# A change to a kernel

A Trainium2 kernel in raw Bass. Each change is traced through the code before it is run; then its result is given, and at the end why.

## The inputs

From the reference program:

~~~python
D_MODEL = 1024
BATCH = 1
SEQ = 256
DEPTH = 1
DN_HEADS = 8
DN_HEAD_DIM = 128
DN_WIDTH = DN_HEADS * DN_HEAD_DIM
DN_CONV = 4
DN_CHUNK = 64
MOBA_HEADS = 8
MOBA_HEAD_DIM = 128
MOBA_WIDTH = MOBA_HEADS * MOBA_HEAD_DIM
MOBA_BLOCK = 256
MOBA_TOPK = 3
MOBA_QCHUNK = 16
REL_BUCKETS = 32
REL_MAX_DIST = 2048
N_BRANCH = 2
SPLITS = (3 * DN_WIDTH, DN_WIDTH, DN_HEADS, DN_HEADS, 3 * MOBA_WIDTH, MOBA_WIDTH, N_BRANCH * D_MODEL)
D_IN_PROJ = sum(SPLITS)
NORM_EPS = 1e-6
NEG_INF = -1e30
kernel_name = 'hybrid_deltanet_moba_block'
_drawn_inputs = setup_inputs
def setup_inputs(seed: int = 0) -> dict:
    key = jax.random.key(seed)
    ks = jax.random.split(key, 12)
    f32 = jnp.float32
    x = jax.random.normal(ks[0], (BATCH, SEQ, D_MODEL), f32)
    norm_pre_w = 1.0 + 0.1 * jax.random.normal(ks[1], (D_MODEL,), f32)
    w_in = jax.random.normal(ks[2], (D_MODEL, D_IN_PROJ), f32) * D_MODEL ** -0.5
    b_gate = 0.1 * jax.random.normal(ks[3], (N_BRANCH * D_MODEL,), f32)
    conv_w = jax.random.normal(ks[4], (DN_CONV, 3 * DN_WIDTH), f32) * DN_CONV ** -0.5
    dn_a_log = jnp.log(jax.random.uniform(ks[5], (DN_HEADS,), f32, minval=1.0, maxval=16.0))
    dt = jnp.exp(jax.random.uniform(ks[6], (DN_HEADS,), f32, minval=math.log(1e-3), maxval=math.log(1e-1)))
    dn_dt_bias = dt + jnp.log(-jnp.expm1(-dt))
    dn_onorm_w = 1.0 + 0.1 * jax.random.normal(ks[7], (DN_HEAD_DIM,), f32)
    rel_bias = 0.5 * jax.random.normal(ks[8], (REL_BUCKETS, MOBA_HEADS), f32)
    w_branch = jax.random.normal(ks[9], (N_BRANCH, DN_WIDTH, D_MODEL), f32) * DN_WIDTH ** -0.5
    w_out = jax.random.normal(ks[10], (D_MODEL, D_MODEL), f32) * D_MODEL ** -0.5
    norm_post_w = 1.0 + 0.1 * jax.random.normal(ks[11], (D_MODEL,), f32)
    return {'x': x, 'norm_pre_w': norm_pre_w, 'w_in': w_in, 'b_gate': b_gate, 'conv_w': conv_w,
            'dn_a_log': dn_a_log, 'dn_dt_bias': dn_dt_bias, 'dn_onorm_w': dn_onorm_w,
            'rel_bias': rel_bias, 'w_branch': w_branch, 'w_out': w_out, 'norm_post_w': norm_post_w}
def setup_inputs(seed=0):
    import zlib
    import numpy as np
    out = dict(_drawn_inputs(seed))
    spreads = {}
    factors = {}
    for name, (base, spread) in spreads.items():
        noise = np.random.default_rng([zlib.crc32(name.encode()), seed]).standard_normal(out[name].shape)
        drawn = base * np.exp(spread * noise) if base else spread * noise
        out[name] = __import__('jax').numpy.asarray(drawn.astype(out[name].dtype))
    for name, factor in factors.items():
        out[name] = (out[name] * factor).astype(out[name].dtype)
    return out
~~~

## The kernel

This version passes the check below. Parts that the changes do not touch are left out, as marked.

~~~python
from contextlib import ExitStack
import numpy as np
import concourse.bass as bass
from concourse import mybir
F32 = mybir.dt.float32
F32R = mybir.dt.float32r
ALU = mybir.AluOpType
ACT = mybir.ActivationFunctionType
AX_X = mybir.AxisListType.X
P = 128
HALF = P // 2
D = 1024
SEQ = 256
NC = SEQ // P
KT = D // P
HEADS = 8
EPS = 1e-6
NEG_INF = -1e30
BUCKETS, MAX_DIST = 32, 2048
SCALE = float(P) ** -0.5
CONV = 4
BLK = 32
NBLK = P // BLK
SLOTS = 4
LEAD = 2
WARM = 8
FIRST = "KVKKKVKKKKVVVVVV"
K_TILES = [n for n, kind in enumerate(FIRST) if kind == "K"]
V_TILES = [n for n, kind in enumerate(FIRST) if kind == "V"]
EARLY = 12
GATES_A = len(FIRST)
HEAD0 = GATES_A + EARLY
PER_HEAD = 6
GATES_B = HEAD0 + HEADS * PER_HEAD
BRANCH0 = GATES_B + 2 * KT - EARLY
# ... lines 36 to 54 left out
def shape_constants():
# ... lines 56 to 60 left out
    half = BUCKETS // 2
    far = np.maximum(dist, 1).astype(np.float32)
    large = half + (np.log(far / np.float32(half)) / np.float32(np.log(MAX_DIST / half))
                    * np.float32(BUCKETS - half)).astype(np.int32)
    bucket = np.where(dist < half, np.maximum(dist, 0), np.minimum(large, BUCKETS - 1))
# ... lines 66 to 70 left out
def build(nc, x, norm_pre_w, w_in, b_gate, conv_w, dn_a_log, dn_dt_bias, dn_onorm_w, rel_bias, w_branch, w_out,
          norm_post_w, consts, onehot, out):
    with ExitStack() as ctx:
        def sb(name, shape, dt=F32):
            return ctx.enter_context(nc.sbuf_tensor(name, shape, dt))
        def sem(name):
            return ctx.enter_context(nc.semaphore(name))
        banks = ctx.enter_context(nc.psum_tensor("banks", [P, 8 * 512], F32))
        bank = [banks[:, 512 * i:512 * i + 512] for i in range(8)]
        bA, bB, bC, bD, bE, bF = bank[2:]
        raw = sb("raw", [P, SLOTS, D])
        w_hi = sb("w_hi", [P, SLOTS, D], F32R)
        w_lo = sb("w_lo", [P, SLOTS, D], F32R)
# ... lines 84 to 87 left out
        vec = sb("vec", [P, ROWS])
        vec_half = sb("vec_half", [P, ROWS])
        won = sb("won", [P, 1])
        wbd = sb("wbd", [P, KT, 2 * HEADS])
        wbd2 = sb("wbd2", [P, KT, 4 * HEADS], F32R)
# ... lines 93 to 100 stand in the diff
        gt = sb("gt", [P, 12, NC, HEADS])
        tab = sb("tab", [P, 11, HEADS])
        ng = sb("ng", [P, NC, HEADS])
        grow = sb("grow", [HEADS, SEQ])
        ssqk = sb("ssqk", [P, NC, HEADS])
        tk = sb("tk", [P, 2, NC, HEADS])
        power = sb("power", [P, 2, NC, 2])
        acc = sb("acc", [P, 2, SEQ])
        tacc = sb("tacc", [P, 2, SEQ])
        kT_all = sb("kT_all", [P, HEADS, SEQ])
        k0_all = sb("k0_all", [P, HEADS, P])
        act = sb("act", [P, 2, 2, SEQ])
        bT = sb("bT", [P, 2, SEQ])
        tz = sb("tz", [P, 2, SEQ])
        gza = sb("gza", [P, 2, SEQ])
        gzb = sb("gzb", [P, SEQ])
        th_a = sb("th_a", [P, KT, SEQ])
        late = EARLY - KT
        th_E = sb("th_E", [P, late + HEADS, SEQ])
# ... lines 120 to 126 left out
        junk = sb("junk", [P, 512])
        so = sb("so", [P, 8])
        lac = sb("lac", [P, 2, 2, P])
        sc = sb("sc", [P, BIAS_W])
# ... lines 131 to 138 stand in the diff
        def two(start):
            return sub[:, start:start + 256].rearrange("p (c n) -> p c n", c=NC)
        u2, xl, oo, on = [two(0), two(256)], two(512), two(768), two(1024)
        v0, v0d, s1, r1, qs, v1 = (sub[:, 1280 + P * i:1280 + P * i + P] for i in range(6))
        th_b = th_E[:, 0:KT, :]
        E_all = th_E[:, late:late + HEADS, :].rearrange("p h (c n) -> p h c n", c=NC)
        E_flat = th_E[:, late:late + HEADS, :].rearrange("p h n -> p (h n)")
        la_all = xin[:].rearrange("p c n -> p (c n)").rearrange("p (h c n) -> p h c n", h=HEADS, c=NC)
        climbing = xin[:].rearrange("p c n -> p (c n)").rearrange("p (h n) -> p h n", h=HEADS)
# ... lines 148 to 153 stand in the diff
        flat_bias = bias[:].rearrange("p h n -> p (h n)")
        bias_rows = nc.dram_tensor("bias_rows", [HEADS, BIAS_W], F32, kind="Internal").ap()
        g_rows = nc.dram_tensor("g_rows", [HEADS, SEQ], F32, kind="Internal").ap()
        m_blocks = nc.dram_tensor("m_blocks", [HEADS * NC, NBLK, BLK, BLK], F32, kind="Internal").ap()
# ... lines 158 to 164 left out
        def one(a):
            return a.rearrange("p (a n) -> p a n", a=1)
        def chunks(a):
            return a.rearrange("p (c n) -> p c n", c=NC)
        def lo_done(n):
            return 2 if isinstance(n, int) and n == 0 else n + 3
# ... lines 171 to 185 left out
        s_bT = sem("s_bT")
# ... lines 187 to 204 left out
        s_gate_th = sem("s_gate_th")
# ... lines 206 to 211 left out
        s_gz = sem("s_gz")
# ... lines 213 to 215 left out
        s_hi = sem("s_hi")
# ... lines 217 to 225 left out
        s_lo = sem("s_lo")
        s_m2 = sem("s_m2")
        s_m32 = sem("s_m32")
        s_m_hi = sem("s_m_hi")
# ... lines 230 to 264 left out
        s_raw = [sem(f"s_raw{i}") for i in range(SLOTS)]
# ... lines 266 to 283 left out
        s_tile = sem("s_tile")
        s_turned = sem("s_turned")
        s_tz = sem("s_tz")
# ... lines 287 to 301 left out
        s_ya32 = sem("s_ya32")
        s_yb32 = sem("s_yb32")
        s_yhi_a = sem("s_yhi_a")
        s_yhi_b = sem("s_yhi_b")
# ... lines 306 to 311 stand in the diff
            for c in range(NC):
                sp.dma_start(xin[:, c, :], x[0, c * P:(c + 1) * P, :]).then_inc(s_x_in[c], 16)
            sp.dma_start(cst[:, 0:P], consts[:, 0:P]).then_inc(s_ident, 16)
            sp.dma_start(rows[0:R_GATE, :], conv_w.rearrange("k (t p) -> (k t) p", p=P)).then_inc(s_rows, 16)
# ... lines 316 to 318 left out
            def load(n, t, src):
                if t % 2 == 0 and not (isinstance(n, int) and n < SLOTS):
                    sp.wait_ge(s_lo, n)
                slot = t % SLOTS
                sp.dma_start(raw[:, slot, :].rearrange("p (k n) -> p k n", k=src.shape[1]), src).then_inc(s_raw[slot], 16)
# ... lines 324 to 342 left out
            for g in range(EARLY):
                load(GATES_A + g, GATES_A + g, w_tile(COL_GATE + P * g))
            for h in range(HEADS):
                for t in range(PER_HEAD):
                    n = HEAD0 + PER_HEAD * h + t
                    load(n, n, w_tile(HEAD_COLS[t] + P * h))
            for g in range(EARLY, 2 * KT):
                load(GATES_B + g - EARLY, GATES_B + g - EARLY, w_tile(COL_GATE + P * g))
            with sp.Fori(0, KT // 2) as i:
                for t in range(4):
                    load(BRANCH0 + i * 4 + t, t, w_branch[1 - t % 2][:, bass.ds((i * 2 + t // 2) * P, P)]
# ... lines 354 to 356 left out
            for k in range(KT):
# ... lines 358 to 367 left out
        def _(pool):
# ... lines 369 to 410 left out
            def mask_decay(half):
                pool.wait_ge((s_E_in, s_E_in2)[half], 16)
                part = E_all[:, 4 * half:4 * half + 4].rearrange("p h c n -> p (h c) n")
# ... lines 414 to 416 left out
            def store_blocks(half):
                pool.wait_ge(s_la, 8 * half + 8)
                for b in range(NBLK):
                    part = slice(BLK * b, BLK * b + BLK)
# ... lines 421 to 485 left out
            for b in range(NBLK):
                part = slice(BLK * b, BLK * b + BLK)
# ... lines 488 to 531 left out
        def _(sa):
            ac = nc.scalar.activation
# ... lines 534 to 541 left out
            ac(flat_bias[:, D:D + D // 2], xin[:, 1, 0:D // 2], ACT.Square,
               accum_out=tiny[:, 1:2]).then_inc(s_pre_sq[1], 1)
            sa.wait_ge(s_pre_r, 3)
            ac(xn[:, 0, :], xin[:, 0, :], ACT.Copy, scale=tiny[:, 2:3]).then_inc(s_pre_x[0], 1)
            sa.wait_ge(s_vec, 2)
            split_hi(0, 0, 1)
            for k in range(KT):
                sa.wait_ge(s_hT, k + 1)
                ac(h_hi[:, k, :], bank[k][:, 0:SEQ], ACT.Copy, scale=vec[:, R_PRE + k:R_PRE + k + 1]).then_inc(s_h_hi, 1)
            split_hi(1, 1, 1)
            sa.wait_ge(s_bd_w, 16)
            nc.scalar.copy(wbd2[:, :, 0:2 * HEADS], wbd[:]).then_inc(s_bd_hi, 1)
            def gates(S):
                if S == 7:
                    sa.wait_ge(s_bd, 1)
                    ac(gt[:, 0], bd[:, :, 0:HEADS], ACT.Tanh, scale=0.5).then_inc(s_ga, 1)
                    sa.wait_ge(s_gv, 2)
                    ac(gt[:, 2], gt[:, 1], ACT.Abs).then_inc(s_ga, 1)
                    sa.wait_ge(s_ga, 2)
                    ac(gt[:, 3], gt[:, 2], ACT.Exp, scale=-1.0).then_inc(s_ga, 1)
                    sa.wait_ge(s_small, 32)
                    ac(tiny[:, 16:24], alog[:], ACT.Exp).then_inc(s_ga, 1)
                    sa.wait_ge(s_gs, 1)
                    ac(gt[:, 5], gt[:, 4], ACT.Ln).then_inc(s_ga, 1)
                elif S == 13:
                    sa.wait_ge(s_gc, 3)
                    ac(tab[:, 7, :], tab[:, 5, :], ACT.Exp).then_inc(s_tab, 1)
                    ac(tab[:, 8, :], gt[:, 9, 0], ACT.Exp).then_inc(s_tab, 1)
            def decay(i):
                h, c = i // NC, i % NC
                sa.wait_ge(s_Em, h // 4 + 1)
                ac(E_all[:, h, c, :], E_all[:, h, c, :], ACT.Exp, bias=ng[:, c, h:h + 1]).then_inc(s_E, 1)
            def key_front(j, s):
                a = j % 2
                if s == 0:
                    sa.wait_ge(s_tile, K_TILES[j] + 1)
                    if j >= 2:
                        sa.wait_ge(s_kact, j - 1)
                    ac(acc[:, a, :], bank[a][:, 0:SEQ], ACT.Copy, scale=tap(CONV - 1, 1, j)).then_inc(s_tap0, 1)
                elif s == 2:
                    sa.wait_ge(s_tap, 3 * j + 3)
                    ac(tacc[:, a, :], acc[:, a, :], ACT.Tanh, scale=0.5).then_inc(s_tanh, 1)
            def key_tokens(j):
                sa.wait_ge(s_kt_p, j + 1)
                ps = bD[:, 0:256]
                for c in range(NC):
                    if j or c:
                        sa.wait_ge(s_ksq, 2 * j + c)
                    ac(junk[:, 0:P], ps[:, P * c:P * c + P], ACT.Square,
                       accum_out=ssqk[:, c, j:j + 1]).then_inc(s_ksq, 1)
                nc.scalar.copy(k0_all[:, j, :], ps[:, 0:P]).then_inc(s_k0, 1)
            def value_front(i):
                group, c = i // NC, i % NC
# ... lines 595 to 606 stand in the diff
                t, ps = s // 3 - 1, bank[n % 2][:, 0:SEQ]
# ... lines 608 to 630 stand in the diff
                    sa.wait_ge(s_v_p, g + 1)
                    sa.wait_ge(s_vn, HEADS // 2)
                    if g >= 2:
                        sa.wait_ge(s_r1, g - 1)
                    for c in range(NC):
                        ac(vb[:, c, :], bA[:, P * c:P * c + P], ACT.Copy, scale=tab[:, 2 + c, g:g + 1]).then_inc(s_vb, 1)
# ... lines 637 to 639 left out
                    for c in range(NC):
                        if g or c:
                            sa.wait_ge(s_qsq, 2 * g + c)
                        ac(junk[:, P:2 * P], bB[:, P * c:P * c + P], ACT.Square,
                           accum_out=ssq[:, c:c + 1]).then_inc(s_qsq, 1)
                elif s == 17:
                    sa.wait_ge(s_nmx, g + 1)
                    ac(sc[:, 0:256], sc[:, 0:256], ACT.Exp, bias=mx[:, 2:3], accum_out=mx[:, 4:5]).then_inc(s_pexp, 1)
                    ac(sc[:, 256:384], sc[:, 256:384], ACT.Exp, bias=mx[:, 3:4],
                       accum_out=mx[:, 5:6]).then_inc(s_pexp, 1)
                elif s == 19:
                    sa.wait_ge(s_rsum, g + 1)
                    ac(sc[:, 0:256], sc[:, 0:256], ACT.Copy, scale=mx[:, 6:7]).then_inc(s_pn, 1)
                    ac(sc[:, 256:384], sc[:, 256:384], ACT.Copy, scale=mx[:, 7:8]).then_inc(s_pn, 1)
                elif s == 22:
                    sa.wait_ge(s_pt_p, g + 1)
                    nc.scalar.copy(pt[:], bB[:, 0:BIAS_W]).then_inc(s_pt, 1)
                elif s == 26:
                    sa.wait_ge(s_yb32, g + 1)
                    nc.scalar.copy(y_hi[:, 1, g:g + 1, :], one(y32[:, 1, :])).then_inc(s_yhi_b, 1)
            def stage_w(g, s):
                if s == 1:
                    sa.wait_ge(s_v0_p, g + 1)
                    ac(v0d, bE[:, 0:P], ACT.Copy, scale=tab[:, 6, g:g + 1]).then_inc(s_v0, 1)
                    ac(v0, bE[:, 0:P], ACT.Copy, scale=tab[:, 0, g:g + 1]).then_inc(s_v0, 1)
                elif s == 3:
                    sa.wait_ge(s_s1_p, g + 1)
                    nc.scalar.copy(s1, bE[:, 0:P]).then_inc(s_s1, 1)
                elif s == 4:
# ... lines 669 to 671 left out
                    ac(junk[:, 256:384], oo[:, 0, :], ACT.Square, scale=P ** -0.5, accum_out=so[:, 0:1]).then_inc(s_so, 1)
                elif s == 5:
                    sa.wait_ge(s_qs_p, g + 1)
                    ac(qs, bF[:, P:2 * P], ACT.Copy, scale=tab[:, 7, g:g + 1]).then_inc(s_qs, 1)
                elif s == 8:
                    sa.wait_ge(s_v1_p, g + 1)
                    ac(v1, bE[:, 0:P], ACT.Copy, scale=tab[:, 1, g:g + 1]).then_inc(s_v1, 1)
                elif s == 11:
                    sa.wait_ge(s_oo, 2 * g + 2)
                    sa.wait_ge(s_so, 2 * g + 1)
                    ac(junk[:, 256:384], oo[:, 1, :], ACT.Square, scale=P ** -0.5,
                       accum_out=so[:, 1:2]).then_inc(s_so, 1)
                elif s == 13:
                    sa.wait_ge(s_f, 2 * g + 2)
                    for c in range(NC):
                        ac(on[:, c, :], oo[:, c, :], ACT.Copy, scale=so[:, 6 + c:7 + c]).then_inc(s_on, 1)
                elif s == 15:
                    sa.wait_ge(s_ya32, g + 1)
                    nc.scalar.copy(y_hi[:, 0, g:g + 1, :], one(y32[:, 0, :])).then_inc(s_yhi_a, 1)
            for S in range(3 * BRANCH0):
                n, part = S // 3, S % 3
                gates(S)
                for j in range(HEADS):
                    key_front(j, S - 3 * K_TILES[j] - 3)
# ... lines 696 to 704 left out
                for g in range(HEADS):
                    stage_w(g, S - W0 - UW_STRIDE * g)
                    stage_a(g, S - A0 - A_STRIDE * g)
                    if 3 <= S - A0 - A_STRIDE * g < 3 + A_STRIDE:
# ... lines 709 to 723 stand in the diff
                        nc.scalar.copy(m_hi[:, bass.ds(d, 1), :], m32.rearrange("p (a n) -> p a n", a=1)).then_inc(s_m_hi, 1)
            for k in range(KT - LEAD):
                split_hi(OUT0 + k + LEAD, k + LEAD, (OUT0 + k + LEAD) // SLOTS + 1)
            for b in range(2 * NC):
                sa.wait_ge(s_o_p, b + 1)
                ac(squares, bank[2 + b], ACT.Square, scale=D ** -0.5,
# ... lines 730 to 732 left out
        def _(ve):
            v = nc.vector
            def split_lo(n, t):
                ve.wait_ge(s_hi, n + 1)
                if not (isinstance(n, int) and n < SLOTS):
                    ve.wait_ge(s_tile, n - SLOTS + 1)
                cols = slice(0, D)
                v.tensor_tensor(w_lo[:, t % SLOTS, cols], raw[:, t % SLOTS, cols],
                                w_hi[:, t % SLOTS, cols].bitcast(F32), ALU.subtract).then_inc(s_lo, 1)
            v.memset(acc[:, 0, :], 0.0).then_inc(s_zero, 1)
            ve.wait_ge(s_x_in[1], 16)
            v.tensor_tensor_reduce(flat_bias[:, D + D // 2:2 * D], xin[:, 1, D // 2:],
                                   xin[:, 1, D // 2:], 1.0, 0.0, ALU.mult, ALU.add, tiny[:, 4:5]).then_inc(s_pre_sq[1], 1)
            ve.wait_ge(s_vec_p, 1)
            v.tensor_copy(vec[:], bank[7][:, 0:ROWS]).then_inc(s_vec, 1)
            ve.wait_ge(s_vec, 1)
            v.tensor_scalar(vec_half[:], vec[:], 0.5, None, ALU.mult).then_inc(s_vec, 1)
            ve.wait_ge(s_pre_r, 5)
            v.tensor_scalar(xn[:, 1, :], xin[:, 1, :], tiny[:, 3:4], None, ALU.mult).then_inc(s_pre_x[1], 1)
            def first_lo(n, half, signal):
                cols = slice(D // 2 * half, D // 2 * half + D // 2)
                ve.wait_ge(s_hi, n + 1)
                v.tensor_tensor(w_lo[:, n, cols], raw[:, n, cols], w_hi[:, n, cols].bitcast(F32),
                                ALU.subtract).then_inc(signal, 1)
            first_lo(0, 0, s_lo)
            for k in range(KT):
                ve.wait_ge(s_h_hi, k + 1)
                v.scalar_tensor_tensor(out=h_lo[:, k, :], in0=bank[k][:, 0:SEQ], scalar=vec[:, R_PRE + k:R_PRE + k + 1],
                                       in1=h_hi[:, k, :].bitcast(F32), op0=ALU.mult, op1=ALU.subtract).then_inc(s_h_lo, 1)
            ve.wait_ge(s_lo, 2)
            first_lo(1, 0, s_lo)
            first_lo(1, 1, s_lo)
# ... lines 765 to 767 left out
            v.tensor_scalar(won[:], vec[:, R_ON:R_ON + 1], -0.5, None, ALU.mult).then_inc(s_vec, 1)
            def gates(S):
                if S == 5:
                    ve.wait_ge(s_bd_m, 1)
                    v.tensor_copy(bd_T, bA[0:4 * HEADS, 0:SEQ]).then_inc(s_bd_t, 1)
# ... lines 773 to 805 left out
            def key_front(j, s):
# ... lines 807 to 812 left out
                elif s == 3:
                    ve.wait_ge(s_tanh, j + 1)
                    v.scalar_tensor_tensor(out=kT_all[:, j, :], in0=tacc[:, a, :], scalar=1.0, in1=acc[:, a, :],
                                           op0=ALU.add, op1=ALU.mult).then_inc(s_kact, 1)
            def similarity(j):
# ... lines 818 to 823 left out
                for c in range(NC):
                    ps = (bA, bC)[j % 2][:, P * c:P * c + P]
                    v.scalar_tensor_tensor(out=la_all[:, j, c, :], in0=ps, scalar=tab[:, c, j:j + 1],
                                           in1=E_all[:, j, c, :], op0=ALU.mult, op1=ALU.mult).then_inc(s_la, 1)
            def blocks(start, size):
                return sub[:, start:start + 2 * 528].rearrange("p (b x) -> p b x", b=2)[:, :, 0:size]
            def substitution(i):
                if i == 0:
# ... lines 832 to 839 left out
                    v.tensor_tensor(share, pairs[:, :, :, 1, 0:16], above.to_broadcast([P, 2, 7, 16]),
                                    ALU.mult).then_inc(s_mdiag, 1)
                    ve.wait_ge(s_mdiag, 2)
                    v.tensor_tensor(pairs[:, :, :, 0, 0:16], pairs[:, :, :, 0, 0:16], share, ALU.add).then_inc(s_mdiag, 1)
# ... lines 844 to 859 left out
                v.tensor_tensor(term, solved.to_broadcast(shape), rows_m.to_broadcast(shape), ALU.mult).then_inc(s_sub, 1)
                ve.wait_ge(s_sub, 2 * i + 1)
                v.tensor_reduce(t0.rearrange("p m k -> p k m")[:, low:low + count, m:m + cols], term, AX_X,
                                ALU.add).then_inc(s_sub, 1)
            def front(h, s):
                n = HEAD0 + PER_HEAD * h + s // 3 - 1
                t, ps = s // 3 - 1, bank[n % 2]
                if t < 2 and s % 3 < 2:
                    base = 24 + 6 * h + 3 * t
                    if s % 3 == 0:
                        ve.wait_ge(s_tap0, HEADS + 2 * h + t + 1)
                    conv(ps, t, 2 * t, h, base, ((1, 2), (3,))[s % 3])
                elif s == 9:
                    ve.wait_ge(s_tanh, HEADS + h + 1)
                    if h >= 2:
                        ve.wait_ge(s_A_p, h - 1)
# ... lines 876 to 885 stand in the diff
                    ve.wait_ge(s_A_p, g + 1)
                    if g >= 2:
                        ve.wait_ge(s_o1_p, g - 1)
                    v.tensor_tensor(at, chunks(bA[:, 0:256]), E_all[:, g], ALU.mult).then_inc(s_A, 1)
                elif s == 15:
# ... lines 891 to 895 left out
                    v.scalar_tensor_tensor(out=sc[:, 0:256], in0=bC[:, 0:256], scalar=SCALE, in1=bias[:, g, :],
                                           op0=ALU.mult, op1=ALU.add).then_inc(s_sc, 1)
                    v.scalar_tensor_tensor(out=sc[:, 256:384], in0=bC[:, 256:384], scalar=SCALE, in1=bias[:, g, P:2 * P],
                                           op0=ALU.mult, op1=ALU.add).then_inc(s_sc, 1)
# ... lines 900 to 904 left out
                    v.tensor_scalar(mx[:, 2:4], mx[:, 0:2], -1.0, None, ALU.mult).then_inc(s_nmx, 1)
# ... lines 906 to 908 left out
                elif s == 25:
                    ve.wait_ge(s_pv_p, g + 1)
                    ve.wait_ge(s_gz, 2 * g + 2)
                    if g:
                        ve.wait_ge(s_ylo_b, g)
                    v.scalar_tensor_tensor(out=y32[:, 1, :], in0=bA[:, 0:SEQ], scalar=0.5, in1=gzb[:],
                                           op0=ALU.mult, op1=ALU.mult).then_inc(s_yb32, 1)
                elif s == 27:
                    ve.wait_ge(s_yhi_b, g + 1)
                    v.tensor_tensor(y_lo[:, 1, g:g + 1, :], one(y32[:, 1, :]),
                                    y_hi[:, 1, g:g + 1, :].bitcast(F32), ALU.subtract).then_inc(s_ylo_b, 1)
# ... lines 920 to 957 left out
            def stage_w(g, s):
# ... lines 959 to 961 left out
                elif s == 5:
                    ve.wait_ge(s_ks_p, g + 1)
                    ve.wait_ge(s_vb, 2 * g + 2)
                    v.scalar_tensor_tensor(out=r1, in0=bE[:, 0:P], scalar=tab[:, 7, g:g + 1], in1=vb2[:, g % 2, 1, :],
                                           op0=ALU.mult, op1=ALU.add).then_inc(s_r1, 1)
                elif s == 10:
                    ve.wait_ge(s_o1_p, g + 1)
                    ve.wait_ge(s_qs, g + 1)
                    v.tensor_tensor(oo[:, 1, :], bF[:, 0:P], qs, ALU.add).then_inc(s_oo, 1)
                elif s == 14:
# ... lines 972 to 974 left out
                    ve.wait_ge(s_gz, 2 * g + 1)
                    v.scalar_tensor_tensor(out=y32[:, 0, :], in0=bF[:, 0:SEQ], scalar=won[:], in1=gza[:, g % 2, :],
                                           op0=ALU.mult, op1=ALU.mult).then_inc(s_ya32, 1)
                elif s == 16:
                    ve.wait_ge(s_yhi_a, g + 1)
                    v.tensor_tensor(y_lo[:, 0, g:g + 1, :], one(y32[:, 0, :]),
                                    y_hi[:, 0, g:g + 1, :].bitcast(F32), ALU.subtract).then_inc(s_ylo_a, 1)
            for S in range(3 * BRANCH0):
                n, part = S // 3, S % 3
                gates(S)
                for j in range(HEADS):
                    key_front(j, S - 3 * K_TILES[j] - 3)
# ... lines 987 to 990 left out
                    stage_u(g, S - U0 - UW_STRIDE * g)
                    stage_a(g, S - A0 - A_STRIDE * g)
                    if 3 <= S - A0 - A_STRIDE * g < 3 + A_STRIDE:
                        front(g, S - A0 - A_STRIDE * g)
# ... lines 995 to 1013 stand in the diff
                        v.tensor_tensor(m32, m2[:, 0, :], m2[:, 1, :], ALU.add).then_inc(s_m32, 1)
                        ve.wait_ge(s_m_hi, d + 2)
                        v.tensor_tensor(m_lo[:, bass.ds(d, 1), :], one(m32), m_hi[:, bass.ds(d, 1), :].bitcast(F32),
                                        ALU.subtract).then_inc(s_m_lo, 1)
            for k in range(KT - LEAD):
                split_lo(OUT0 + k + LEAD, k + LEAD)
            ve.wait_ge(s_post, 16)
            for c in range(NC):
                for e in range(2):
                    cols = slice(512 * e, 512 * e + 512)
                    ve.wait_ge(s_o_sq, 2 * c + e + 1)
                    v.tensor_tensor(res[:, c, cols], bank[2 + 2 * c + e], post[:, cols], ALU.mult).then_inc(s_o_w, 1)
                ve.wait_ge(s_o_w, 2 * c + 2)
                ve.wait_ge(s_o_r, c + 1)
                ve.wait_ge(s_raw[c], 16 * (TILES // SLOTS + 1))
                for e in range(2):
                    cols = slice(512 * e, 512 * e + 512)
                    v.scalar_tensor_tensor(out=res[:, c, cols], in0=res[:, c, cols], scalar=tiny[:, 30 + c:31 + c],
                                           in1=raw[:, c, cols], op0=ALU.mult, op1=ALU.add).then_inc(s_o_f, 1)
        @block.tensor
        def _(pe):
            mm = nc.tensor.matmul
            tp = nc.tensor.transpose
            pe.wait_ge(s_zero, 1)
            for n in range(WARM):
                if n == WARM - 3:
                    pe.wait_ge(s_rows, 64)
                    pe.wait_ge(s_ident, 16)
                    tp(bank[7][:, 0:ROWS], rows[0:ROWS, :], ident[0:ROWS, 0:ROWS]).then_inc(s_vec_p, 1)
                mm(bank[6][:, 0:SEQ], acc[:, 0, 0:P], acc[:, 0, :], start=True, stop=True)
            for c in range(NC):
                pe.wait_ge(s_pre_x[c], 1)
            for k in range(KT):
                if k == 7:
                    pe.wait_ge(s_vec, 1)
                for c in range(NC):
                    last = tp(bank[k][:, P * c:P * c + P], xn[:, c, P * k:P * k + P], ident)
                last.then_inc(s_hT, 1)
            def gates(S):
                if S == 4:
                    pe.wait_ge(s_bd_s, 1)
                    pe.wait_ge(s_h_lo, KT)
                    for k in range(KT):
                        for h_part in (h_hi, h_lo):
                            last = mm(bA[0:4 * HEADS, 0:SEQ], wbd2[:, k, :], h_part[:, k, :],
                                      start=k == 0 and h_part is h_hi, stop=k == KT - 1 and h_part is h_lo)
                    last.then_inc(s_bd_m, 1)
                elif S == 6:
                    pe.wait_ge(s_bd_t, 1)
                    for c in range(NC):
                        last = tp(bA[:, 256 + 4 * HEADS * c:256 + 4 * HEADS * (c + 1)], bd_T[:, P * c:P * c + P],
                                  ident[0:4 * HEADS, 0:4 * HEADS])
                    last.then_inc(s_bd_p, 1)
                    pe.wait_ge(s_hot, 32)
                    pe.wait_ge(s_relb, 1)
                    mm(bB[0:HEADS, 0:BIAS_W], relb[:], hot, start=True, stop=True).then_inc(s_bias_p, 1)
                elif S == 12:
# ... lines 1071 to 1073 left out
                    for c in range(NC):
                        mm(bB[0:HEADS, P * c:P * c + P], tab[:, 9 + c, :], tri, start=True, stop=True)
                    mm(bA[:, 0:16], tri, tab[:, 9:11, :], start=True, stop=True)
                    mm(bA[:, 16:32], ones, tab[:, 9:11, :], start=True, stop=True).then_inc(s_gc_p, 1)
            def third(n, t, part, right_hi, right_lo, first_tile=False, out_bank=None):
                ps = bank[t % 2 if out_bank is None else out_bank][:, 0:SEQ]
                slot = t % SLOTS
                if part == 0:
                    pe.wait_ge(s_hi, n + 1)
                    pe.wait_ge(s_lo, lo_done(n) if not isinstance(n, int) or n != 1 else 3)
                elif isinstance(n, int) and n == 1:
                    pe.wait_ge(s_lo, 4)
                for i in range(8 * part, 8 * part + 8):
                    k, which = i // 3, i % 3
                    if first_tile and which == 0:
                        pe.wait_ge(s_h_lo, max(k, 1) + 1)
                    w = (w_lo if which == 2 else w_hi)[:, slot, P * k:P * k + P]
                    r = (right_lo if which == 1 else right_hi)[:, k, :]
# ... lines 1092 to 1097 stand in the diff
                if part == 0:
                    pe.wait_ge(s_hi, n + 1)
                    pe.wait_ge(s_lo, lo_done(n))
                for m in range(4 * part, 4 * part + 4):
                    kk, c, which = m // 6, m // 3 % 2, m % 3
                    if group == 1 and q == 0 and m == 3:
                        pe.wait_ge(s_vtok, 1)
                    left = (h_lo if which == 2 else h_hi)[:, 2 * q + kk, P * c:P * c + P]
                    right = (w_lo if which == 1 else w_hi)[:, slot, 512 * kk:512 * kk + 512]
                    last = mm(((bE, bF), (bB, bE))[group][c], left, right, start=q == 0 and kk == 0 and which == 0,
                              stop=q == 3 and kk == 1 and which == 2)
                    if q == 3 and kk == 1 and which == 2 and c == 0:
                        last.then_inc(s_vg_p, 1)
                if part == 2:
                    last.then_inc(s_tile, 1)
                    if q == 3:
                        pe.wait_ge(s_tile, n + 1)
                        pe.sem_inc(s_vg_p, 1)
            def bank_free(n):
                if n < GATES_A:
                    j = K_TILES.index(n)
                    if j >= 2:
                        pe.wait_ge(s_tap, 3 * (j - 1))
                elif n < HEAD0:
                    g = n - GATES_A
                    if g < 2:
                        pe.wait_ge(s_tap, 3 * (HEADS - 1 + g))
                    else:
                        pe.wait_ge(s_gate_th, g - 1)
                elif n < GATES_B:
                    h, t = (n - HEAD0) // PER_HEAD, (n - HEAD0) % PER_HEAD
                    if t < 2:
# ... lines 1130 to 1136 stand in the diff
                        pe.wait_ge(s_bT, 2 * h + t - 3)
# ... lines 1138 to 1146 stand in the diff
                    pe.wait_ge(s_k0, j)
                else:
                    pe.wait_ge(s_h_lo, KT)
                for c in range(NC):
                    last = tp(bD[:, P * c:P * c + P], kT_all[:, j, P * c:P * c + P], ident)
                last.then_inc(s_kt_p, 1)
            def similarity(j):
# ... lines 1154 to 1157 left out
                for c in range(NC):
                    k = kT_all[:, j, P * c:P * c + P]
                    last = mm((bA, bC)[j % 2][:, P * c:P * c + P], k, k, start=True, stop=True)
                last.then_inc(s_G_p, 1)
            def stage_a(g, s):
                p = g % 2
                q_T, v_T = act[:, p, 0, :], act[:, p, 1, :]
                if s == 11:
                    pe.wait_ge(s_act, g + 1)
                    if g:
                        pe.wait_ge(s_yb32, g)
# ... lines 1169 to 1172 left out
                    for c in range(NC):
                        last = tp(bA[:, P * c:P * c + P], v_T[:, P * c:P * c + P], ident)
                    last.then_inc(s_v_p, 1)
                    for c in range(NC):
                        last = tp(bB[:, P * c:P * c + P], q_T[:, P * c:P * c + P], ident)
                    last.then_inc(s_q_p, 1)
                elif s == 13:
                    pe.wait_ge(s_vb, 2 * g + 2)
                    for c in range(NC):
                        last = mm(bA[:, P * c:P * c + P], kT_all[:, g, P * c:P * c + P],
                                  q_T[:, P * c:P * c + P], start=True, stop=True)
                    last.then_inc(s_A_p, 1)
                elif s == 14:
                    pe.wait_ge(s_bT, 2 * g + 2)
                    if g:
                        pe.wait_ge(s_sc, 2 * g)
                    mm(bC[:, 0:256], bT[:, 1, P:2 * P], bT[:, 0, :], start=True, stop=True)
                    mm(bC[:, 256:384], bT[:, 1, 0:P], bT[:, 0, 0:P], start=True, stop=True).then_inc(s_sc_p, 1)
# ... lines 1191 to 1196 left out
                elif s == 24:
                    pe.wait_ge(s_pt, g + 1)
                    pe.wait_ge(s_A, g + 1)
                    mm(bA[:, 0:256], vtok_all[:, 0, P * g:P * g + P], pt[:, 0:256], start=True, stop=False,
                       skip_group_check=True)
                    mm(bA[:, P:2 * P], vtok_all[:, 1, P * g:P * g + P], pt[:, 256:384], start=False, stop=True,
                       skip_group_check=True).then_inc(s_pv_p, 1)
            def stage_u(g, s):
# ... lines 1205 to 1218 left out
                elif s == 6:
                    pe.wait_ge(s_u12, 2 * g + 2)
                    mm(bD[:, 2 * P:3 * P], lac[:, g % 2, 1, :], T[:, :, 0:HALF], start=True, stop=True).then_inc(s_x_p, 1)
                elif s == 9:
                    pe.wait_ge(s_x, 5 * g + 5)
                    pe.wait_ge(s_u, 6 * g + 4)
                    mm(bD[:, 3 * P:4 * P], xl[:, 1, :], U[:, :, HALF:], start=True, stop=True).then_inc(s_d_p, 1)
            def stage_w(g, s):
                U, at, vb, p = u2[g % 2], at2[:, g % 2], vb2[:, g % 2], g % 2
                if s == 0:
# ... lines 1229 to 1232 left out
                    mm(bE[:, 0:P], U[:, 0, :], vb[:, 0, :], start=True, stop=True).then_inc(s_v0_p, 1)
                elif s == 2:
                    pe.wait_ge(s_v0, 2 * g + 2)
                    mm(bE[:, 0:P], k0_all[:, g, :], v0d, start=True, stop=True).then_inc(s_s1_p, 1)
                    pe.wait_ge(s_A, g + 1)
                    if g:
                        pe.wait_ge(s_ya32, g)
                    mm(bF[:, 0:P], at[:, 0, :], v0, start=True, stop=True).then_inc(s_o0_p, 1)
                elif s == 4:
                    pe.wait_ge(s_s1, g + 1)
                    mm(bE[:, 0:P], kT_all[:, g, P:2 * P], s1, start=True, stop=True).then_inc(s_ks_p, 1)
                    pe.wait_ge(s_oo, 2 * g + 1)
                    mm(bF[:, P:2 * P], act[:, p, 0, P:2 * P], s1, start=True, stop=True).then_inc(s_qs_p, 1)
                elif s == 7:
                    pe.wait_ge(s_r1, g + 1)
                    mm(bE[:, 0:P], U[:, 1, :], r1, start=True, stop=True).then_inc(s_v1_p, 1)
                elif s == 9:
                    pe.wait_ge(s_v1, g + 1)
                    pe.wait_ge(s_qs, g + 1)
                    mm(bF[:, 0:P], at[:, 1, :], v1, start=True, stop=True).then_inc(s_o1_p, 1)
                elif s == 14:
                    pe.wait_ge(s_on, 2 * g + 2)
                    pe.wait_ge(s_oo, 2 * g + 2)
                    for c in range(NC):
                        last = tp(bF[:, P * c:P * c + P], on[:, c, :], ident)
                    last.then_inc(s_ot_p, 1)
            for S in range(3 * BRANCH0):
                n, part = S // 3, S % 3
# ... lines 1261 to 1267 left out
                    stage_u(g, S - U0 - UW_STRIDE * g)
                    stage_a(g, S - A0 - A_STRIDE * g)
                if n < GATES_A and FIRST[n] == "V":
                    value_third(n, part)
# ... lines 1272 to 1288 stand in the diff
                              w[:, (OUT0 + k) % SLOTS, 512 * e:512 * e + 512],
                              start=k == 0 and m is m_hi and w is w_hi, stop=k == KT - 1 and m is m_lo)
                return last
            for k in range(KT - SLOTS):
                pe.wait_ge(s_hi, OUT0 + k + 1)
                pe.wait_ge(s_lo, lo_done(OUT0 + k))
                pe.wait_ge(s_m_lo, k + 1)
                for c in range(NC):
                    for e in range(2):
                        last = out_products(k, c, e)
                last.then_inc(s_tile, 1)
            for c in range(NC):
                for halves in ((range(2),) if c == 0 else ((0,), (1,))):
                    for k in range(KT - SLOTS, KT):
                        if c == 0:
                            pe.wait_ge(s_hi, OUT0 + k + 1)
                            pe.wait_ge(s_lo, lo_done(OUT0 + k))
                            pe.wait_ge(s_m_lo, k + 1)
                        for e in halves:
                            last = out_products(k, c, e)
                            if k == KT - 1:
                                last.then_inc(s_o_p, 1)
_INS = ['x', 'norm_pre_w', 'w_in', 'b_gate', 'conv_w', 'dn_a_log', 'dn_dt_bias', 'dn_onorm_w', 'rel_bias',
        'w_branch', 'w_out', 'norm_post_w']
def kernel(**inputs):
# ... lines 1314 to 1321 left out
    args.append(nc.dram_tensor("out_0_dram", (1, SEQ, D), F32, kind="ExternalOutput").ap())
# ... lines 1323 to 1325 left out
~~~

## The check

Each version is built for the chip and then run in the instruction-level simulator with its race detector on. The run must end, and the outputs must be finite and agree with the reference within bounds. A version can fail by a data race, a semaphore race, a deadlock, NaN or inf, wrong values, a read of memory that it has not written, or a refusal by the build. The simulator fills memory that was never written with NaN and refuses most reads of bytes that still belong to an earlier tile.

## Change 1, to the kernel above

~~~diff
--- before.py
+++ after.py
@@ -93,8 +93,7 @@
         bd_lo = sb("bd_lo", [P, NC, 2 * HEADS])
         alog = sb("alog", [P, HEADS])
         dtb = sb("dtb", [P, HEADS])
-        h_hi = sb("h_hi", [P, KT, SEQ], F32R)
-        h_lo = sb("h_lo", [P, KT, SEQ], F32R)
+        h_parts = sb("h_parts", [P, KT, 2, SEQ], F32R)
         bias = sb("bias", [P, HEADS, SEQ])
         tiny = sb("tiny", [P, 32])
         bd = sb("bd", [P, NC, 2 * HEADS])
@@ -131,8 +130,7 @@
         mx = sb("mx", [P, 8])
         pt = sb("pt", [P, BIAS_W])
         y32 = sb("y32", [P, 2, SEQ])
-        y_hi = sb("y_hi", [P, 2, HEADS, SEQ], F32R)
-        y_lo = sb("y_lo", [P, 2, HEADS, SEQ], F32R)
+        y_parts = sb("y_parts", [P, 2, HEADS, 2, SEQ], F32R)
         m0 = sub[:, 0:D]
         t0 = sub[:, D:D + 512].rearrange("p (m k) -> p m k", k=BLK)
         products = sub[:, D + 512:2 * D + 512]
@@ -148,6 +146,8 @@
         m2, m32 = acc, tacc[:, 0, :]
         squares = T_all[:].rearrange("p h c n -> p (h c n)")[:, 0:512]
         post = vtok_all[:, 0, :]
+        h_hi, h_lo = h_parts[:, :, 0, :], h_parts[:, :, 1, :]
+        y_hi, y_lo = y_parts[:, :, :, 0, :], y_parts[:, :, :, 1, :]
         m_hi, m_lo = h_hi, h_lo
         hot, brow, rows = sc[0:BUCKETS + 1, :], pt[0:HEADS, :], y32[:, 0, 0:P]
         bd_T = y32[0:4 * HEADS, 1, :]
@@ -306,6 +306,13 @@
         s_ylo_a = sem("s_ylo_a")
         s_ylo_b = sem("s_ylo_b")
         s_zero = sem("s_zero")
+        s_b_lo = sem("s_b_lo")
+        s_gate_lo = sem("s_gate_lo")
+        s_gate_sum = sem("s_gate_sum")
+        s_m_part = sem("s_m_part")
+        s_z_lo = sem("s_z_lo")
+        s_m_sum = sem("s_m_sum")
+        s_z_sum = sem("s_z_sum")
         block = ctx.enter_context(nc.Block())
         @block.sync
         def _(sp):
@@ -595,12 +602,19 @@
                 sa.wait_ge(s_vg_p, i + 1)
                 nc.scalar.copy(vtok_all[:, c, 512 * group:512 * group + 512],
                                ((bE, bF), (bB, bE))[group][c]).then_inc(s_vtok, 1)
-            def gate_front(g):
+            def gate_front(g, half=0):
                 n = GATES_A + g if g < EARLY else GATES_B + g - EARLY
-                sa.wait_ge(s_tile, n + 1)
-                if g >= EARLY:
+                th = th_a[:, g, :] if g < KT else th_b[:, g - KT, :]
+                if g < EARLY:
+                    sa.wait_ge(s_tile, n + 1)
+                elif half == 0:
+                    sa.wait_ge(s_tile, n + 1)
                     sa.wait_ge(s_A, g - EARLY + 1)
-                ac((th_a[:, g, :] if g < KT else th_b[:, g - KT, :]), bank[n % 2][:, 0:SEQ], ACT.Tanh, scale=0.5,
+                    nc.scalar.copy(th, bank[n % 2][:, SEQ:]).then_inc(s_gate_lo, 1)
+                    return
+                else:
+                    sa.wait_ge(s_gate_sum, g - EARLY + 1)
+                ac(th, bank[n % 2][:, 0:SEQ] if g < EARLY else th, ACT.Tanh, scale=0.5,
                    bias=vec_half[:, R_GATE + g:R_GATE + g + 1]).then_inc(s_gate_th, 1)
             def front(h, s):
                 n = HEAD0 + PER_HEAD * h + s // 3 - 1
@@ -608,23 +622,30 @@
                 if s == 8:
                     sa.wait_ge(s_tap, 24 + 6 * h + 6)
                     ac(tacc[:], acc[:], ACT.Tanh, scale=0.5).then_inc(s_tanh, 1)
-                if s % 3:
-                    return
-                sa.wait_ge(s_tile, n + 1)
-                if t < 2:
+                if t < 2 and s % 3 == 0:
+                    sa.wait_ge(s_tile, n + 1)
                     if t == 0:
                         sa.wait_ge(s_kact, HEADS)
                         if h:
                             sa.wait_ge(s_act, h)
                     ac(acc[:, t, :], ps, ACT.Copy, scale=tap(CONV - 1, 2 * t, h)).then_inc(s_tap0, 1)
-                elif t < 4:
+                elif 2 <= t < 4 and s % 3 == 0:
+                    sa.wait_ge(s_tile, n + 1)
                     if t == 2 and h:
                         sa.wait_ge(s_sc_p, h)
-                    nc.scalar.copy(bT[:, t - 2, :], ps).then_inc(s_bT, 1)
-                else:
+                    nc.scalar.copy(bT[:, t - 2, :], bank[n % 2][:, SEQ:]).then_inc(s_b_lo, 1)
+                elif t >= 4 and s % 3 == 0:
+                    sa.wait_ge(s_tile, n + 1)
+                    if t == 4 and h >= 2:
+                        sa.wait_ge(s_ya32, h - 1)
+                    elif t == 5 and h:
+                        sa.wait_ge(s_yb32, h)
+                    nc.scalar.copy(gza[:, h % 2, :] if t == 4 else gzb[:], bank[n % 2][:, SEQ:]).then_inc(s_z_lo, 1)
+                elif t >= 4 and s % 3 == 1:
                     if h:
                         sa.wait_ge(s_gz, 2 * (h - 1) + t - 3)
-                    ac(tz[:, t - 4, :], ps, ACT.Tanh, scale=0.5).then_inc(s_tz, 1)
+                    sa.wait_ge(s_z_sum, 2 * h + t - 3)
+                    ac(tz[:, t - 4, :], gza[:, h % 2, :] if t == 4 else gzb[:], ACT.Tanh, scale=0.5).then_inc(s_tz, 1)
             def stage_a(g, s):
                 vb = vb2[:, g % 2]
                 if s == 12:
@@ -709,15 +730,20 @@
                         front(g, S - A0 - A_STRIDE * g)
                 if part == 0 and 0 <= n - 1 - GATES_A < EARLY:
                     gate_front(n - 1 - GATES_A)
-                if part == 0 and n > GATES_B:
-                    gate_front(n - 1 - GATES_B + EARLY)
+                if part < 2 and n > GATES_B:
+                    gate_front(n - 1 - GATES_B + EARLY, part)
                 if part == 1:
                     split_hi(n + LEAD, n + LEAD, (n + LEAD) // SLOTS + 1)
-            gate_front(2 * KT - 1)
+            for half in range(2):
+                gate_front(2 * KT - 1, half)
             sa.sem_inc(s_m_hi, 1)
             with sa.Fori(0, KT // 2) as i:
                 for t in range(4):
                     split_hi(BRANCH0 + i * 4 + t + LEAD, t + LEAD, BRANCH0 // SLOTS + i + (t + LEAD) // SLOTS + 1)
+                    sa.wait_ge(s_tile, BRANCH0 + i * 4 + t + 1)
+                    if t % 2 == 0:
+                        sa.wait_ge(s_m32, i * 2 + t // 2 + 1)
+                    nc.scalar.copy(m2[:, t % 2, :], bank[t % 2][:, SEQ:]).then_inc(s_m_part, 1)
                     if t % 2:
                         d = i * 2 + t // 2
                         sa.wait_ge(s_m32, d + 2)
@@ -876,10 +902,23 @@
                         ve.wait_ge(s_qs_p, h - 1)
                     v.scalar_tensor_tensor(out=act[:, h % 2], in0=tacc[:], scalar=1.0, in1=acc[:], op0=ALU.add,
                                            op1=ALU.mult).then_inc(s_act, 1)
+                elif 2 <= t < 4 and s % 3 == 0:
+                    ve.wait_ge(s_b_lo, 2 * h + t - 1)
+                    v.tensor_tensor(bT[:, t - 2, :], ps[:, 0:SEQ], bT[:, t - 2, :], ALU.add).then_inc(s_bT, 1)
                 elif t >= 4 and s % 3 == 0:
+                    ve.wait_ge(s_z_lo, 2 * h + t - 3)
+                    gz = gza[:, h % 2, :] if t == 4 else gzb[:]
+                    v.tensor_tensor(gz, ps[:, 0:SEQ], gz, ALU.add).then_inc(s_z_sum, 1)
+                elif t >= 4 and s % 3 == 2:
                     ve.wait_ge(s_tz, 2 * h + t - 3)
-                    v.scalar_tensor_tensor(out=(gza[:, h % 2, :] if t == 4 else gzb[:]), in0=tz[:, t - 4, :], scalar=1.0,
-                                           in1=ps[:, 0:SEQ], op0=ALU.add, op1=ALU.mult).then_inc(s_gz, 1)
+                    ve.wait_ge(s_z_sum, 2 * h + t - 3)
+                    gz = gza[:, h % 2, :] if t == 4 else gzb[:]
+                    v.scalar_tensor_tensor(out=gz, in0=tz[:, t - 4, :], scalar=1.0, in1=gz, op0=ALU.add,
+                                           op1=ALU.mult).then_inc(s_gz, 1)
+            def gate_front(g):
+                n = GATES_B + g - EARLY
+                ve.wait_ge(s_gate_lo, g - EARLY + 1)
+                v.tensor_tensor(th_b[:, g - KT, :], bank[n % 2][:, 0:SEQ], th_b[:, g - KT, :], ALU.add).then_inc(s_gate_sum, 1)
             def stage_a(g, s):
                 at = at2[:, g % 2]
                 if s == 14:
@@ -995,19 +1034,26 @@
                 for i in range(STEPS):
                     if SUB_AT[i] == S:
                         substitution(i)
+                if part == 0 and n > GATES_B:
+                    gate_front(n - 1 - GATES_B + EARLY)
                 if part == 2:
                     split_lo(n + LEAD, n + LEAD)
+            gate_front(2 * KT - 1)
             ve.sem_inc(s_m32, 1)
             ve.sem_inc(s_m2, 2)
+            ve.sem_inc(s_m_sum, 2)
             with ve.Fori(0, KT // 2) as i:
                 for t in range(4):
                     split_lo(BRANCH0 + i * 4 + t + LEAD, t + LEAD)
                     d = i * 2 + t // 2
                     ve.wait_ge(s_tile, BRANCH0 + i * 4 + t + 1)
-                    if t % 2 == 0:
-                        ve.wait_ge(s_m_hi, d + 1)
+                    ve.wait_ge(s_m_part, i * 4 + t + 1)
+                    v.tensor_tensor(m2[:, t % 2, :], bank[t % 2][:, 0:SEQ], m2[:, t % 2, :], ALU.add).then_inc(s_m_sum, 1)
+                    ve.wait_ge(s_m_sum, i * 4 + t + 3)
+                    if t < 2:
+                        ve.wait_ge(s_gate_th, 2 * KT)
                     v.scalar_tensor_tensor(out=one(m2[:, t % 2, :]), in0=(th_a if t % 2 else th_b)[:, bass.ds(d, 1), :],
-                                           scalar=1.0, in1=one(bank[t % 2][:, 0:SEQ]), op0=ALU.add,
+                                           scalar=1.0, in1=one(m2[:, t % 2, :]), op0=ALU.add,
                                            op1=ALU.mult).then_inc(s_m2, 1)
                     if t % 2:
                         ve.wait_ge(s_m2, 2 * (d + 2))
@@ -1092,6 +1138,23 @@
                     last = mm(ps, w, r, start=i == 0, stop=i == 23)
                 if part == 2:
                     last.then_inc(s_tile, 1)
+            def wide_third(n, t, part, right):
+                ps = bank[t % 2]
+                slot = t % SLOTS
+                if part == 0:
+                    pe.wait_ge(s_hi, n + 1)
+                    pe.wait_ge(s_lo, lo_done(n))
+                for i in ((0, 1, 2, 3, 4), (5, 6, 7, 8, 9), (10, 11, 12, 13, 14, 15))[part]:
+                    k = i // 2
+                    if i % 2 == 0:
+                        mm(ps, w_hi[:, slot, P * k:P * k + P], right[:, k], start=k == 0, stop=k == KT - 1)
+                    else:
+                        last = mm(ps[:, 0:SEQ], w_lo[:, slot, P * k:P * k + P], right[:, k, 0], start=False, stop=k == KT - 1,
+                                  skip_group_check=True)
+                if part == 2:
+                    last.then_inc(s_tile, 1)
+            def wide(n):
+                return n >= GATES_B or n >= HEAD0 and (n - HEAD0) % PER_HEAD >= 2
             def value_third(n, part):
                 i, slot = V_TILES.index(n), n % SLOTS
                 group, q = i // 4, i % 4
@@ -1130,7 +1193,7 @@
                         if h == 0:
                             pe.wait_ge(s_gate_th, EARLY - 1 + t)
                         else:
-                            pe.wait_ge(s_gz, 2 * (h - 1) + t + 1)
+                            pe.wait_ge(s_z_sum, 2 * (h - 1) + t + 1)
                     elif t < 4:
                         pe.wait_ge(s_tap, 24 + 6 * h + 3 * (t - 1))
                     else:
@@ -1138,9 +1201,9 @@
                 else:
                     g = n - GATES_B
                     if g < 2:
-                        pe.wait_ge(s_gz, 2 * (HEADS - 1) + g + 1)
+                        pe.wait_ge(s_z_sum, 2 * (HEADS - 1) + g + 1)
                     else:
-                        pe.wait_ge(s_gate_th, EARLY + g - 1)
+                        pe.wait_ge(s_gate_sum, g - 1)
             def key_tokens(j):
                 pe.wait_ge(s_kact, j + 1)
                 if j:
@@ -1272,17 +1335,20 @@
                 else:
                     if part == 0:
                         bank_free(n)
-                    third(n, n, part, h_hi, h_lo, first_tile=n == 0,
-                          out_bank=K_TILES.index(n) % 2 if n < GATES_A else None)
+                    if wide(n):
+                        wide_third(n, n, part, h_parts)
+                    else:
+                        third(n, n, part, h_hi, h_lo, first_tile=n == 0,
+                              out_bank=K_TILES.index(n) % 2 if n < GATES_A else None)
             with pe.Fori(0, KT // 2) as i:
                 for t in range(4):
-                    pe.wait_ge(s_m2, i * 4 + t + 1)
+                    pe.wait_ge(s_m_sum, i * 4 + t + 1)
                     if t < 2:
-                        pe.wait_ge(s_gate_th, 2 * KT - 1 + t)
+                        pe.wait_ge(s_gate_sum, 2 * KT - EARLY - 1 + t)
                     for part in range(3):
                         if part == 2 and t < 2:
                             pe.wait_ge((s_ylo_b, s_ylo_a)[t], HEADS)
-                        third(BRANCH0 + i * 4 + t, t, part, y_hi[:, 1 - t % 2], y_lo[:, 1 - t % 2])
+                        wide_third(BRANCH0 + i * 4 + t, t, part, y_parts[:, 1 - t % 2])
             def out_products(k, c, e):
                 for m, w in ((m_hi, w_hi), (m_hi, w_lo), (m_lo, w_hi)):
                     last = mm(bank[2 + 2 * c + e], m[:, k, P * c:P * c + P],
~~~

### Trace

**Step 1. Diff hunks in order.**
- h_hi/h_lo become views of `h_parts` [P, KT, 2, SEQ]; y_hi/y_lo become views of `y_parts` [P, 2, HEADS, 2, SEQ].
- Seven semaphores are added: s_b_lo, s_gate_lo, s_gate_sum, s_m_part, s_z_lo, s_m_sum, s_z_sum.
- ScalarE `gate_front` gains `half`. For g >= 12 it copies the right half-bank to th, then later applies Tanh in place.
- ScalarE `front`: tiles t=2,3 copy the right half to bT (s_b_lo). Tiles t=4,5 copy it to gza/gzb (s_z_lo), and Tanh moves to s%3==1.
- ScalarE main and branch loops: two-part gate calls, plus a copy of the right half to m2 (s_m_part).
- VectorE `front`: new bT add (s_bT), new gz add (s_z_sum), and the gz product at s%3==2. A VectorE `gate_front` is added.
- VectorE branch loop: add into m2 (s_m_sum), then the product in place. The wait on s_m_hi is removed.
- TensorE: `wide_third`, `wide`, `bank_free` waits changed to s_z_sum and s_gate_sum, and the branch loop goes wide.

**Step 2. Views and shapes.** `right[:, k]` of h_parts is [P, 2, 256], 512 moving elements, and `ps` is the 512-column bank. That is 2 KiB, one bank, within the matmul limit. The group's first matmul has start on the full bank, so the bits are cleared once. The w_lo product has start=False on columns 0:256 and accumulates. Left becomes hi·hi + lo·hi and right becomes hi·lo. i runs 0–4, 5–9, 10–15, so k covers 0..7 with both terms. The arithmetic is sound. Splitting one buffer into two views adds no bytes.

**Step 3. y readiness in the branch.** Parts 0 and 1 now read y_lo for heads 0..4. The old code read i up to 15, so k up to 5, with y_lo up to k=4. For the b half, TensorE's stage_a(7, 11) waits `s_yb32, g` = 7. VectorE's seventh yb32 comes after `ve.wait_ge(s_ylo_b, g)` with g=6, so heads 0..5 are complete. For the a half, stage_w(7, 2) waits s_ya32 at 7; the matching s_ylo_a wait lies in left-out lines 972 to 974. The set of y_lo heads read before the part-2 wait has not grown.

**Step 4. z tiles.** For t=4, s=15, ScalarE copies and increments s_z_lo to 2h+1. VectorE waits `2 * h + t - 3` = 2h+1, adds, and s_z_sum becomes 2h+1. ScalarE at s=16 waits for that value and runs Tanh. VectorE at s=17 waits s_tz and multiplies. For t=5 the steps are 18, 19, 20. TensorE's next-head t=0 waits s_z_sum 2(h-1)+1, which is the t=4 sum of the head before in the same bank, and that sum itself waited on the ScalarE copy. Counts agree.

**Step 5. bT tiles.** Is every t in {2, 3} summed? ScalarE, t=2 means s//3-1=2 with s%3==0, so s=9; t=3 means s=12. Its chain begins with a standalone `if s == 8`, then `if t < 2 ...` and `elif 2 <= t < 4 and s % 3 == 0`. Both s=9 and s=12 enter, and s_b_lo reaches 2 for h=0.

VectorE's chain is one if/elif:
- `if t < 2 and s % 3 < 2:` is false at s=9, since t=2.
- `elif s == 9:` is true and does the act product.
- `elif 2 <= t < 4 and s % 3 == 0:` is therefore never reached at s=9.

At s=12 the second arm is false and the third is taken with t=3: wait s_b_lo >= 2·0+3-1 = 2, add into bT[:,1], increment s_bT.

So VectorE increments s_bT once per head, and the t=2 add is never emitted. ScalarE no longer increments s_bT, because its old `.then_inc(s_bT, 1)` was replaced by s_b_lo. No printed line increments it elsewhere.

**Step 6. Who waits on s_bT, head 0.** TensorE computes tile t during steps 3t..3t+2 of the head's frame.
- t=4 at s=12: the bank_free wait `s_bT, 2 * h + t - 3` is 1. VectorE's s=12 add supplies 1, needing only tile t=3, finished at s=11. It passes.
- stage_a(0, 14): `pe.wait_ge(s_bT, 2 * g + 2)` is 2. The value is 1.

The next increment can come only from h=1's s=12 add. That needs s_b_lo >= 4, so ScalarE needs s_tile for h=1's t=3 tile, which TensorE issues after this blocked wait. TensorE's stream is in order, so it never gets there. Even without this wait, bank_free for h=0, t=5 asks s_bT >= 2 and would block too. The cycle is TensorE → s_bT → VectorE → s_b_lo → ScalarE → s_tile → TensorE.

**Step 7. Could something fail sooner?** TensorE reuses bank 0 for t=4 after s_bT >= 1. ScalarE's read of bank 0 for t=2 precedes its t=3 copy, whose s_b_lo VectorE waited on, and VectorE never reads that tile. No race arises there. The missing left half would give wrong bT[:,0], but its first reader is the score matmul placed behind the blocked wait. Key, value and early gate tiles are not wide (n < 28) and keep their old code.

**Step 8. Gates B and the branch loop, briefly.** g=12..15: bank_free for g'=2 waits s_gate_sum 1, matching the bank. th_b[4+i] overlays E_all[i], guarded by s_A. In the loop, s_m_sum starts at 2. Tile k waits k+1, the sum of tile k-2, and VectorE waits k+3 for its own. ScalarE's m2 write at even t waits s_m32 >= d+1, after both halves of d-1 were read. The removed s_m_hi wait guarded m32, and `ve.wait_ge(s_m_hi, d + 2)` in the previous pair still covers it. These hold, but are never reached.

**Step 9. Weighing.** The fault in steps 5 and 6 is decided by Python control flow at build, so it holds on every schedule. The t=2 sum is shadowed by `elif s == 9`, s_bT stays one short, and TensorE should stop in head 0 at stage_a s=14, before wrong scores can be used. The forecast is a deadlock.

Verdict before the run: it deadlocks (chance of passing: 3 in 100).

### Result

The version deadlocked.

~~~text
DeadlockException: Deadlock detected!
simulate(): machine quiescent with 29 timeline(s) still parked — deadlock:
  core 0 I-121: parked on SemWait { wait: SyncWait { sync_type: semaphore, id: 155, ant_name: Some("s_lo"), wait_mode: sem_ge_imm, wait_value: Some(38), wait_reg: None }, receive_overhead_ns: 0 }
  core 0 I-1941: parked on SemWait { wait: SyncWait { sync_type: semaphore, id: 207, ant_name: Some("s_sc_p"), wait_mode: sem_ge_imm, wait_value: Some(1), wait_reg: None }, receive_overhead_ns: 11 }
  core 0 I-3811: parked on SemWait { wait: SyncWait { sync_type: semaphore, id: 115, ant_name: Some("s_bT"), wait_mode: sem_ge_imm, wait_value: Some(2), wait_reg: None }, receive_overhead_ns: 29 }
  core 0 I-405: parked on SemWait { wait: SyncWait { sync_type: semaphore, id: 210, ant_name: Some("s_so"), wait_mode: sem_ge_imm, wait_value: Some(2), wait_reg: None }, receive_overhead_ns: 35 }
[cut]
~~~

## Trying a fix

Steps 5 and 6 found this fault: the cut message parks I-3811 on `s_bT` at 2, the wait of `stage_a(0, 14)`, with `s_sc_p` at 1 behind it. The repair must emit VectorE's sum at s=9 besides the `act` product, so its arm starts a new `if`.

~~~diff
--- before.py
+++ after.py
@@ -903,5 +903,5 @@
                     v.scalar_tensor_tensor(out=act[:, h % 2], in0=tacc[:], scalar=1.0, in1=acc[:], op0=ALU.add,
                                            op1=ALU.mult).then_inc(s_act, 1)
-                elif 2 <= t < 4 and s % 3 == 0:
+                if 2 <= t < 4 and s % 3 == 0:
                     ve.wait_ge(s_b_lo, 2 * h + t - 1)
                     v.tensor_tensor(bT[:, t - 2, :], ps[:, 0:SEQ], bT[:, t - 2, :], ALU.add).then_inc(s_bT, 1)
~~~

Both sums are now emitted for each head, so `s_bT` reaches 2h+1 and 2h+2, as `bank_free` and `stage_a` ask. At s=9 VectorE newly waits for the t=2 tile, which TensorE finishes at s=8 without needing that sum. The later arms keep their conditions. The remaining risk is a fault in the z, gate or branch code, which the first run never reached; the counts there agree, so a pass is likely. Chance of passing: 84 in 100.

The patched version passed the check.

The run confirms that the missing sum was the only fault the check could find; the patched version was not run on a chip. The patch cures it and gives nothing up. A t=2 sum inside `elif s == 9:` would also have served. "which the first run never reached" is too wide: early gate tiles take `if g < EARLY:` before head 0. That TensorE finishes t=2 at s=8 rests on the unprinted `A0`.

## Why change 1 failed

The deciding rule comes from the code: an if/elif chain runs the first matching arm only. Before the change ScalarE raised `s_bT` itself at both copies, in a chain keyed on t alone once `if s % 3:` had returned, and VectorE's `elif s == 9:` had no other work to hide. A chip would hang as well (not run); the Trainium skill's page "Debugging Trainium Hangs" lists unsatisfiable semaphore waits as a cause.

The trace in hindsight. The trace's forecast of a deadlock was right. Step 5 decided it by evaluating both chains at s=9 and s=12, and step 6 turned the short count into the blocked wait. Step 7's "its first reader is the score matmul" rests on the printed readers, since parts of the Pool code are left out; step 3 says that the a half's wait lies in left-out lines. Step 6's frame alignment depends on `A0`, which is not printed, though the parked value agrees. The first run does not test step 4, most of step 8 or step 3, which concern code it did not reach; the patched version's pass found no fault there in the simulator.

To carry over. When a change adds an arm to an if/elif chain, evaluate the whole chain in every case that the new arm should serve, then count the semaphore increments actually emitted against each wait on that semaphore. Here the first wait, `bank_free` at 1 for t=4, passes, and a later one at 2 blocks.
